# A change to a kernel

A Trainium2 kernel in Tile. Each change is traced through the code before it is run; then its result is given, and at the end why.

## The inputs

From the reference program:

~~~python
D_MODEL = 1024
BATCH = 1
SEQ = 512
DEPTH = 2
DEC_BATCH = 8
DEC_SEQ = 16
PAST_LEN = 512
CHUNK = 64
Q_BLOCK = 128
EPS = 1e-6
A_CHUNK = 128
A_GROUPS = 4
A_GROUP_DIM = 128
A_HALF = A_GROUPS * A_GROUP_DIM
B_HEADS = 8
B_KV_HEADS = 2
B_HEAD_DIM = 64
B_TOPK_MAX = 256
IDX_HEADS = 8
IDX_DIM = 32
C_HEADS = 8
C_HEAD_DIM = 64
N_BRANCH = 3
D_FF = ((8 * D_MODEL // 3 + 255) // 256) * 256
PLE_DIM = 256
IN_COLS = (2 * A_HALF + (B_HEADS + 2 * B_KV_HEADS) * B_HEAD_DIM + IDX_HEADS * IDX_DIM + IDX_DIM
           + IDX_HEADS + 3 * C_HEADS * C_HEAD_DIM + N_BRANCH * D_MODEL)
kernel_name = 'hybrid_gmlp_dsa_stickbreak_stream_step'
_drawn_inputs = setup_inputs
def setup_inputs(seed: int = 0) -> dict:
    key = jax.random.key(seed)
    ks = jax.random.split(key, 32)
    def nrm(k, shape, scale=1.0):
        return jax.random.normal(k, shape, jnp.float32) * scale
    def gain(k, shape):
        return 1.0 + nrm(k, shape, 0.01)
    return {
        'x_prompt': nrm(ks[0], (BATCH, SEQ, D_MODEL)),
        'x_sample': nrm(ks[1], (DEC_BATCH, DEC_SEQ, D_MODEL)),
        'cache_b_k': nrm(ks[2], (DEPTH, DEC_BATCH, PAST_LEN, B_KV_HEADS, B_HEAD_DIM)),
        'cache_b_v': nrm(ks[3], (DEPTH, DEC_BATCH, PAST_LEN, B_KV_HEADS, B_HEAD_DIM)),
        'cache_b_kidx': nrm(ks[4], (DEPTH, DEC_BATCH, PAST_LEN, IDX_DIM)),
        'cache_c_k': nrm(ks[5], (DEPTH, DEC_BATCH, PAST_LEN, C_HEADS, C_HEAD_DIM)),
        'cache_c_v': nrm(ks[6], (DEPTH, DEC_BATCH, PAST_LEN, C_HEADS, C_HEAD_DIM)),
        'p_prompt': nrm(ks[7], (DEPTH, BATCH, SEQ, PLE_DIM)),
        'p_sample': nrm(ks[8], (DEPTH, DEC_BATCH, DEC_SEQ, PLE_DIM)),
        'norm_mix': gain(ks[9], (DEPTH, D_MODEL)),
        'w_in': nrm(ks[10], (DEPTH, D_MODEL, IN_COLS), D_MODEL ** -0.5),
        'gate_bias': nrm(ks[11], (DEPTH, N_BRANCH * D_MODEL), 0.01),
        'a_vnorm': gain(ks[12], (DEPTH, A_HALF)),
        'a_ws': nrm(ks[13], (DEPTH, A_GROUPS, A_CHUNK, A_CHUNK), A_CHUNK ** -0.5),
        'a_bias': 1.0 + nrm(ks[14], (DEPTH, A_GROUPS, A_CHUNK), 0.1),
        'b_qnorm': gain(ks[15], (DEPTH, B_HEAD_DIM)),
        'b_knorm': gain(ks[16], (DEPTH, B_HEAD_DIM)),
        'w_br_a': nrm(ks[17], (DEPTH, A_HALF, D_MODEL), A_HALF ** -0.5),
        'w_br_b': nrm(ks[18], (DEPTH, B_HEADS * B_HEAD_DIM, D_MODEL), (B_HEADS * B_HEAD_DIM) ** -0.5),
        'w_br_c': nrm(ks[19], (DEPTH, C_HEADS * C_HEAD_DIM, D_MODEL), (C_HEADS * C_HEAD_DIM) ** -0.5),
        'w_out': nrm(ks[20], (DEPTH, D_MODEL, D_MODEL), D_MODEL ** -0.5),
        'norm_ffn': gain(ks[21], (DEPTH, D_MODEL)),
        'w_ffn_in': nrm(ks[22], (DEPTH, D_MODEL, 2 * D_FF), D_MODEL ** -0.5),
        'w_ffn_out': nrm(ks[23], (DEPTH, D_FF, D_MODEL), D_FF ** -0.5),
        'norm_ple': gain(ks[24], (DEPTH, D_MODEL)),
        'w_ple_gate': nrm(ks[25], (DEPTH, D_MODEL, D_MODEL), D_MODEL ** -0.5),
        'w_ple_proj': nrm(ks[26], (DEPTH, PLE_DIM, D_MODEL), PLE_DIM ** -0.5),
    }
def setup_inputs(seed=0):
    import zlib
    import numpy as np
    out = dict(_drawn_inputs(seed))
    spreads = {}
    factors = {'norm_mix': 4.291,
     'gate_bias': 8.0,
     'a_vnorm': 5.789,
     'b_qnorm': 8.0,
     'b_knorm': 5.454,
     'norm_ffn': 5.736,
     'norm_ple': 8.0}
    for name, (base, spread) in spreads.items():
        noise = np.random.default_rng([zlib.crc32(name.encode()), seed]).standard_normal(out[name].shape)
        drawn = base * np.exp(spread * noise) if base else spread * noise
        out[name] = __import__('jax').numpy.asarray(drawn.astype(out[name].dtype))
    for name, factor in factors.items():
        out[name] = (out[name] * factor).astype(out[name].dtype)
    return out
~~~

## The kernel

This version passes the check below. Parts that the changes do not touch are left out, as marked.

~~~python
from contextlib import ExitStack
import numpy as np
import concourse.bass as bass
import concourse.bacc as bacc
import concourse.tile as tile
from concourse import mybir
F32 = mybir.dt.float32
F32R = mybir.dt.float32r
BF = mybir.dt.bfloat16
U32 = mybir.dt.uint32
AF = mybir.ActivationFunctionType
OP = mybir.AluOpType
AX = mybir.AxisListType
PSUM = bass.MemoryType.PSUM
L = 2
D = 1024
NP, NS = 512, 128
NT = NP + NS
HN = NT // 2
KD = D // 128
# ... lines 21 to 23 left out
PAST = 512
NW = 312
N_IQ, N_IK, N_IW, N_CV, N_BV, N_ALL = 0, 256, 288, 296, 808, 936
NK = PAST + 16
NB = 8
# ... lines 29 to 35 left out
for _n, _w in (("au", 512), ("av", 512), ("bq", 512), ("bk", 128), ("bv", 128), ("iq", 256), ("ik", 32), ("iw", 8),
               ("cq", 512), ("ck", 512), ("cv", 512), ("ga", 1024), ("gb", 1024), ("gc", 1024)):
    COL[_n] = _o
    _o += _w
def _cols(name, first, n):
    return np.arange(COL[name] + first, COL[name] + first + n)
def _bq_cols(j):
    return np.concatenate([_cols("bq", 64 * j, 64), _cols("bq", 64 * (j + 4), 64)])
def _br_b_rows():
    return np.concatenate([np.r_[64 * j:64 * j + 64, 64 * (j + 4):64 * (j + 4) + 64] for j in range(4)])
def _chunk(w, ks, cols):
    return [(w, k, cols) for k in ks]
def layer_units():
    units = []
    def full(name, arg, w, cols):
        units.append((name, arg, [_chunk(w, range(KD), cols)]))
    def av(j):
        c = _cols("av", 256 * j, 256)
        units.append(("av", j, [_chunk("w_in", range(0, 4), c), _chunk("w_in", range(4, 8), c)]))
    def branch(b, c):
        ch = [_chunk("w_in", range(KD), _cols("g" + b, 128 * c, 128))]
        if c % 2 == 0:
            ch.append([("w_br_" + b, k, np.arange(128 * e, 128 * e + 128)) for e in (c, c + 1) for k in range(4)])
        units.append(("merge_" + b, c, ch))
    nb = np.concatenate([_cols("iq", 0, 256), _cols("ik", 0, 32), _cols("iw", 0, 8), _cols("cv", 0, 512), _cols("bv", 0, 128)])
# ... lines 61 to 73 stand in the diff
        branch("a", 2 * j)
        branch("a", 2 * j + 1)
    for b in "cb":
        for c in range(KD):
            branch(b, c)
    for c in range(KD):
        full("out", c, "w_out", np.arange(128 * c, 128 * c + 128))
    m0 = 0
    for gi, n in enumerate(FGROUPS):
        for m in range(n):
            lo = 128 * (m0 + m)
            units.append(("ffn", (gi, m), [_chunk("w_ffn_in", range(KD), np.arange(lo, lo + 128)),
                                          _chunk("w_ffn_in", range(KD), np.arange(DFF + lo, DFF + lo + 128))]))
        for c in range(KD):
            units.append(("ffo", (gi, c), [_chunk("w_ffn_out", range(m0, m0 + n), np.arange(128 * c, 128 * c + 128))]))
        m0 += n
    for c in range(KD):
        ch = [_chunk("w_ple_gate", range(KD), np.arange(128 * c, 128 * c + 128))]
        if c % 4 == 0:
            ch.append([("w_ple_proj", k, np.arange(128 * e, 128 * e + 128)) for e in range(c, c + 4) for k in range(2)])
        units.append(("ple", c, ch))
# ... lines 95 to 99 left out
C_ID, C_CM, C_ADM, C_CMS, C_T, C_BO, C_IND, C_PAR, C_N = 0, 128, 256, 384, 400, 416, 418, 426, 442
G_MIX, G_FFN, G_PLE, G_BIAS, G_Q, G_K, G_N = 0, 8, 16, 24, 48, 49, 50
def constants():
# ... lines 103 to 109 left out
    c[:, C_T:C_T + 16] = (p % 16)[:, None] == t[None, :]
    c[:64, C_BO] = 1.0
    c[64:, C_BO + 1] = 1.0
    c[:, C_IND:C_IND + 8] = (p // 16)[:, None] == np.arange(8)[None, :]
# ... lines 114 to 116 left out
    e = np.zeros((128, NB, 128), np.float32)
    for b in range(NB):
        e[:, b, :] = (p[:, None] // 16 == b) & same
    return c, e.reshape(128, NB * 128)
ND, NQ, NTP, NKV = 4, 1, 2, 5
RATE_I, RATE_B, RATE_C = 6, 8, 4
def body(tc, A):
    nc = tc.nc
    with ExitStack() as ex:
        cst = ex.enter_context(tc.tile_pool(name="cst", bufs=1))
        big = ex.enter_context(tc.tile_pool(name="big", bufs=1))
        wp = ex.enter_context(tc.tile_pool(name="wp", bufs=3))
        wk = ex.enter_context(tc.tile_pool(name="wk", bufs=2))
        sm = ex.enter_context(tc.tile_pool(name="sm", bufs=4))
        ps = ex.enter_context(tc.tile_pool(name="ps", bufs=1, space=PSUM))
        K = Net(tc, A, cst, big, wp, wk, sm, ps)
        for l in range(L):
            K.layer(l)
class Net:
    def __init__(self, tc, A, cst, big, wp, wk, sm, ps):
        nc = tc.nc
        self.tc, self.nc, self.A = tc, nc, A
        self.cst, self.big, self.wp, self.wk, self.sm, self.ps = cst, big, wp, wk, sm, ps
        self.con = con = cst.tile([128, C_N], F32, name="con")
        nc.gpsimd.dma_start(con, A["con"])
        self.ident = con[:, C_ID:C_ID + 128]
        self.cmask = con[:, C_CM:C_CM + 128]
        self.adm = con[:, C_ADM:C_ADM + 128]
        self.gcol = []
        for l in range(L):
            g = cst.tile([128, G_N], F32, name=f"gcol{l}")
            nc.gpsimd.dma_start(g, A["cols"][l])
            self.gcol.append(g)
        self.ones = cst.tile([128, 1], F32, name="ones")
        nc.vector.memset(self.ones, 1.0)
        self.zero = cst.tile([128, 1], F32, name="zero")
# ... lines 153 to 161 stand in the diff
        for k in range(KD):
            if k in (0, 3, 6):
                self.load_chunk()
            nc.sync.dma_start(self.x[:, k], A["xT"][:, k])
    def load_chunk(self):
        nc, i = self.nc, self.n_loaded
        self.n_loaded += 1
        w = CHW[i % NCH]
        raw = self.wp.tile([128, 1024], F32, tag="raw", name=f"raw{i}", bufs=2)
        nc.sync.dma_start(raw[:, :w], self.A["w"][i // NCH, i % NCH, :, :w])
        hi = self.wp.tile([128, 1024], F32R, tag="hi", name=f"hi{i}")
        lo = self.wp.tile([128, 1024], F32R, tag="lo", name=f"lo{i}")
        nc.scalar.activation(hi[:, :w], raw[:, :w], AF.Copy)
        nc.vector.tensor_tensor(lo[:, :w], raw[:, :w], hi[:, :w].bitcast(F32), op=OP.subtract)
        self.ready.append((hi, lo))
# ... lines 177 to 180 left out
    def rows(self, ch, first, n, rh, rl, both=False):
        nc = self.nc
        pt = [self.ps.tile([128, 512], F32, tag="d", name="pd", bufs=ND) for _ in range(2)]
        hi, lo = ch
        def one(h, k):
            sl = slice(HN * h, HN * h + HN)
            ws = slice(128 * (first + k), 128 * (first + k) + 128)
            for i, (a, b) in enumerate(((hi, rh), (hi, rl), (lo, rh))):
                nc.tensor.matmul(pt[h][:, :HN], a[:, ws], b[:, k, sl], start=(k == 0 and i == 0), stop=(k == n - 1 and i == 2))
        for u in range(2 * n):
            one(u % 2, u // 2) if both else one(u // n, u % n)
        return pt
    def token_tiles(self, ch, width, spec, xh, xl):
        nc = self.nc
        for t in range(5):
            pt = self.ps.tile([128, 512], F32, tag="d", name="pn", bufs=ND)
            i = 0
            for (hi, lo), ks in zip(ch, spec):
                for kk, k in enumerate(ks):
                    ws = slice(width * kk, width * kk + width)
                    xt = slice(128 * t, 128 * t + 128)
                    for a, b in ((xh, hi), (xl, hi), (xh, lo)):
                        nc.tensor.matmul(pt[:, :width], a[:, k, xt], b[:, ws], start=(i == 0), stop=(i == 3 * KD - 1))
                        i += 1
            yield t, pt
    def split(self, hi, lo, src):
        self.nc.scalar.activation(hi, src, AF.Copy)
        self.nc.vector.tensor_tensor(lo, src, hi.bitcast(F32), op=OP.subtract)
# ... lines 209 to 211 left out
        return self.ps.tile([128, 512], F32, tag="tp", name=name, bufs=NTP)
    def qk2(self, name):
        return self.ps.tile([128, 2, 512], F32, tag="qk", name=name, bufs=NQ)
    def norm(self, x, g0):
        nc, gl = self.nc, self.gl
        xh = self.big.tile([128, KD, NT], F32R, tag="xh", name="xh")
        xl = self.big.tile([128, KD, NT], F32R, tag="xl", name="xl")
        acc = self.wk.tile([128, NT], F32, tag="t", name="nacc")
        for k in range(KD):
            sq = acc if k == 0 else self.wk.tile([128, NT], F32, tag="t2", name="nsq", bufs=1)
            g = gl[:, g0 + k:g0 + k + 1]
            nc.scalar.activation(xh[:, k], x[:, k], AF.Copy, scale=g)
            nc.vector.scalar_tensor_tensor(xl[:, k], x[:, k], g, xh[:, k].bitcast(F32), op0=OP.mult, op1=OP.subtract)
            nc.scalar.activation(sq, x[:, k], AF.Square)
            if k:
                nc.vector.tensor_tensor(acc, acc, sq, op=OP.add)
# ... lines 228 to 231 left out
        nc.vector.tensor_scalar(rsc, cs[:, :5], 1.0 / D, EPS, op0=OP.mult, op1=OP.add)
        nc.gpsimd.tensor_tensor(rsc, rsc, self.half[:, :5], op=OP.pow)
        rs = self.wk.tile([128, NT], F32, tag="rs", name="rs", bufs=1)
        b0, b1 = self.spread(lambda t: rsc[:, t:t + 1].to_broadcast([128, 128]))
        nc.scalar.activation(rs[:, :512], b0, AF.Copy)
        nc.scalar.activation(rs[:, 512:], b1[:, :128], AF.Copy)
# ... lines 238 to 245 left out
    def scaled(self, pt, dst, n0=0):
        for h in range(2):
            sl = slice(HN * h, HN * h + HN)
            self.nc.vector.tensor_tensor(dst[:, sl], pt[h][:, :HN], self.rs[:, sl], op=OP.mult)
    def prompt_part(self, pt, dst, mul=1.0):
        rs = self.rs
        for p, sl in ((pt[0][:, :HN], slice(0, HN)), (pt[1][:, :NP - HN], slice(HN, NP))):
            self.nc.vector.scalar_tensor_tensor(dst[:, sl], p, mul, rs[:, sl], op0=OP.mult, op1=OP.mult)
    def layer(self, l):
        self.l, self.gl = l, self.gcol[l]
        self.S = S = {}
        self.si, self.sc, self.fresh, self.done = [], [], [], set()
        self.mh = self.norm(self.x, G_MIX)
        if l:
            for k in range(KD):
# ... lines 261 to 268 stand in the diff
                phase = ExitStack()
                self.at = phase.enter_context(self.tc.tile_pool(name=f"ff{l}", bufs=2))
            ch = [self.next_chunk() for _ in chunks]
            fresh, self.fresh = self.fresh, []
            getattr(self, "u_" + name)(arg, ch)
            for q, g in fresh:
                q.append(g)
            self.advance(self.si, RATE_I if "is" not in self.done else RATE_B)
# ... lines 277 to 288 stand in the diff
                cost -= next(q[0][1])
            except StopIteration:
                self.done.add(q.pop(0)[0])
    def until(self, q, name):
        while name not in self.done:
            if not q:
                q += [g for p, g in self.fresh if p is q]
                self.fresh = [f for f in self.fresh if f[0] is not q]
            self.advance(q, 1)
    def u_nb(self, j, ch):
        nc, S, A, l = self.nc, self.S, self.A, self.l
        if j == 0:
            ib = self.at.tile([128, 5 * NW + 1152], F32, tag="oh", name="ib", bufs=1)
            S["nat"] = ib[:, 0:5 * NW].rearrange("p (t n) -> p t n", t=5)
            S["iqbd"] = ib[:, 5 * NW:5 * NW + 1024].rearrange("p (j b n) -> p j b n", j=2, b=NB)
# ... lines 304 to 306 left out
            S["kst"] = ir[:, 0:512]
# ... lines 308 to 311 left out
        for t, pt in self.token_tiles(ch, NW, (range(0, 3), range(3, 6), range(6, 8)), *self.mh):
            if j == 0:
                o = S["nat"][:, t]
            elif t < 4:
                o = self.wk.tile([128, NW], F32, tag="t2", name="nbt", bufs=1)
            else:
                o = v4[:, c0 - N_CV:c0 - N_CV + NW]
            nc.scalar.activation(o, pt[:, :NW], AF.Copy, scale=self.rsc[:, t:t + 1])
            nc.gpsimd.dma_start(A["o_nb"][l, t, :, c0:c0 + NW], o)
        if j == 0:
            nc.gpsimd.tensor_copy(v4[:, 0:NW - N_CV], S["nat"][:, 4, N_CV:NW])
            self.fresh.append((self.si, ("ip", self.index_prompt())))
            self.fresh.append((self.si, ("is", self.index_sample())))
    def vpair(self, first):
        vt = self.at.tile([128, 4, 128], F32, tag="vp", name="vp")
        self.nc.gpsimd.dma_start(vt, self.A["o_nb"][self.l, 0:4, :, first:first + 128].rearrange("t p n -> p t n"))
        return vt
    def u_av(self, j, ch):
        nc, S, l = self.nc, self.S, self.l
        if j == 0:
            va = self.big.tile([128, 5120], F32, tag="m20", name="va")
            S["v"] = va[:, :2560].rearrange("p (t n) -> p t n", t=5)
            S["au"] = va[:, 2560:].rearrange("p (g n) -> p g n", g=4)
            S["vss"] = self.sm.tile([128, 2, 5], F32, tag="vss", name="vss", bufs=1)
        v, vss = S["v"], S["vss"]
        for t, pt in self.token_tiles(ch, 256, (range(0, 4), range(4, 8)), *self.mh):
            cs = slice(256 * j, 256 * j + 256)
            nc.scalar.activation(v[:, t, cs], pt[:, :256], AF.Gelu_apprx_tanh, scale=self.rsc[:, t:t + 1])
            sq = self.wk.tile([128, 256], F32, tag="t2", name="vsq", bufs=1)
            nc.scalar.activation(sq, v[:, t, cs], AF.Square, accum_out=vss[:, j, t:t + 1])
# ... lines 342 to 350 stand in the diff
            nc.vector.tensor_tensor(rv, vss[:, 0], vss[:, 1], op=OP.add)
            nc.vector.tensor_scalar(rv, rv, 1.0 / 512, EPS, op0=OP.mult, op1=OP.add)
            nc.gpsimd.tensor_tensor(rv, rv, self.half[:, :5], op=OP.pow)
            for t in range(5):
                nc.vector.scalar_tensor_tensor(v[:, t], v[:, t], rv[:, t:t + 1], vg, op0=OP.mult, op1=OP.mult)
            nc.gpsimd.dma_start(self.A["o_av"][l], v[:, 4])
    def u_au(self, g, ch):
        nc, S = self.nc, self.S
        pt = self.rows(ch[0], 0, KD, *self.mh)
        au = S["au"][:, g]
        self.scaled(pt, au)
        nc.scalar.activation(au, au, AF.Gelu_apprx_tanh)
        v, ws, bias = S["v"], S["ws"], S["bias"]
        p0, p1 = self.tp("gm0"), self.tp("gm1")
        gs = slice(128 * g, 128 * g + 128)
# ... lines 366 to 368 left out
        t = self.wk.tile([128, NT], F32, tag="t", name="gmt")
        nc.vector.tensor_tensor(t[:, :NP].rearrange("p (c i) -> p c i", c=4), p0.rearrange("p (c i) -> p c i", c=4),
                                bias[:, g][:, None, :].to_broadcast([128, 4, 128]), op=OP.add)
        nc.vector.tensor_tensor(t[:, NP:].rearrange("p (b i) -> p b i", b=NB),
                                p1[:, :128].rearrange("p (b i) -> p b i", b=NB),
                                bias[:, g, 0:16][:, None, :].to_broadcast([128, NB, 16]), op=OP.add)
        nc.vector.tensor_tensor(au, t, au, op=OP.mult)
    def bdt(self, tag):
        t = self.at.tile([128, 1024], F32, tag=tag, name=tag, bufs=1)
        self.nc.gpsimd.memset(t, 0.0)
        return t
    def u_cq(self, j, ch):
        nc, S, rs = self.nc, self.S, self.rs
        if j == 0:
            S["cqbd"] = self.bdt("cqbd").rearrange("p (j b n) -> p j b n", j=4, b=NB)
            S["cks"] = self.at.tile([128, 4, 128], F32, tag="cks", name="cks", bufs=1)
# ... lines 385 to 407 stand in the diff
        nc = self.nc
        cs = self.tp("hcs")
        for t in range(5):
            nc.tensor.matmul(cs[:, 2 * t:2 * t + 2], sq[:, 128 * t:128 * t + 128], self.con[:, C_BO:C_BO + 2],
                             start=True, stop=True)
        r = self.sm.tile([128, 10], F32, tag="hr", name="hr")
        nc.vector.tensor_scalar(r, cs[:, :10], 1.0 / div, EPS * 64 / div, op0=OP.mult, op1=OP.add)
        nc.gpsimd.tensor_tensor(dst, r.rearrange("p (t s) -> p t s", s=2),
                                self.half[:, :10].rearrange("p (t s) -> p t s", s=2), op=OP.pow)
    def u_bk(self, j, ch):
        nc, S, l, gl = self.nc, self.S, self.l, self.gl
        pt = self.rows(ch[0], 0, KD, *self.mh)
        z = self.at.tile([128, NT], F32, tag="l", name="bkz", bufs=3)
        self.scaled(pt, z)
        sq = self.wk.tile([128, NT], F32, tag="t2", name="hsq", bufs=1)
        nc.scalar.activation(sq, z, AF.Square)
        r = self.sm.tile([128, 5, 2], F32, tag="rk", name="rk", bufs=1)
        self.head_rms(sq, r, 64)
        self.fresh.append((self.si, ("bk", self.key_norm(z, r))))
    def key_norm(self, z, r):
        nc, S, l, gl = self.nc, self.S, self.l, self.gl
        rb = self.at.tile([128, 5, 2, 64], F32, tag="l", name="hrb", bufs=3)
# ... lines 430 to 443 stand in the diff
        if j == 0:
            S["bqbd"] = self.bdt("bqbd").rearrange("p (b n) -> p b n", b=NB)
            S["bvp"] = self.vpair(N_BV)
            S["rq"] = self.sm.tile([128, 5, 4, 2], F32, tag="rq", name="rq", bufs=1)
# ... lines 448 to 456 stand in the diff
            o = 64 * s + 16 * j
# ... lines 458 to 467 stand in the diff
        nc = self.nc
        o = [self.at.tile([128, 4, NT], F32R, tag=t, name=t + br, bufs=1) for t in ("oh", "ol")]
        for j in range(4):
            if br == "a":
                src = self.S["au"][:, j]
            else:
                src = self.wk.tile([128, NT], F32, tag="t", name="ot")
                nc.gpsimd.dma_start(src, self.A["s_o" + br][self.l, :, j])
            self.split(o[0][:, j], o[1][:, j], src)
        self.S["o"] = o
    def merge(self, br, c, ch):
        nc, S = self.nc, self.S
        pt = self.rows(ch[0], 0, KD, *self.mh)
        g = self.wk.tile([128, NT], F32, tag="t", name="gt")
        self.scaled(pt, g)
        gi = G_BIAS + 8 * "abc".index(br) + c
        nc.scalar.activation(g, g, AF.Sigmoid, bias=self.gl[:, gi:gi + 1])
        if c == 0:
            if br == "a":
                self.until(self.si, "is")
            if br == "c":
                self.until(self.sc, "cs")
            if br == "b":
                self.until(self.si, "bs")
            self.branch_in(br)
            if br == "a":
                S["mg"] = self.big.tile([128, KD, NT], F32, tag="m20", name="mg")
# ... lines 495 to 498 left out
        for h in range(2):
            sl = slice(HN * h, HN * h + HN)
            if br == "a":
                nc.vector.tensor_tensor(mg[:, c, sl], pb[h][:, :HN], g[:, sl], op=OP.mult)
            else:
                nc.vector.tensor_tensor(g[:, sl], pb[h][:, :HN], g[:, sl], op=OP.mult)
                nc.vector.tensor_tensor(mg[:, c, sl], mg[:, c, sl], g[:, sl], op=OP.add)
# ... lines 506 to 511 left out
    def u_out(self, c, ch):
        S = self.S
        if c == 0:
            mh = self.big.tile([128, KD, NT], F32R, tag="xh", name="mh")
            ml = self.big.tile([128, KD, NT], F32R, tag="xl", name="ml")
# ... lines 517 to 519 left out
            S["x"] = self.big.tile([128, KD, NT], F32, tag="m20", name="x")
            src = self.A["xs"] if self.l else self.A["xT"]
# ... lines 522 to 524 left out
    def addx(self, c, pt):
        x = self.S["x"]
        for h in range(2):
            sl = slice(HN * h, HN * h + HN)
            self.nc.vector.tensor_tensor(x[:, c, sl], x[:, c, sl], pt[h][:, :HN], op=OP.add)
    def u_ffn(self, a, ch):
        nc, S = self.nc, self.S
# ... lines 532 to 535 left out
        if m == 0:
            S["mid"] = [self.at.tile([128, KD, NT], F32R, tag=t, name="mid", bufs=1) for t in ("mid0", "mid1")]
        pg = self.rows(ch[0], 0, KD, *S["fx"], both=first)
        g = self.wk.tile([128, NT], F32, tag="t", name="fg")
# ... lines 540 to 542 left out
        u = self.wk.tile([128, NT], F32, tag="t2", name="fu", bufs=1)
# ... lines 544 to 549 left out
    def u_ple(self, c, ch):
        nc, S, l = self.nc, self.S, self.l
# ... lines 552 to 567 left out
        for h in range(2):
            sl = slice(HN * h, HN * h + HN)
# ... lines 570 to 582 left out
    def index_prompt(self):
        nc, S, wk = self.nc, self.S, self.wk
        nat, kst, qst, iqbd, ikr = S["nat"], S["kst"], S["qst"], S["iqbd"], S["ikr"]
# ... lines 586 to 599 left out
        for i in range(1, 4):
# ... lines 601 to 604 left out
            for hh in range(2):
# ... lines 606 to 608 left out
                qs = qst[:, 4 * hh:4 * hh + 4].rearrange("p h n -> p (h n)")
# ... lines 610 to 612 left out
            sc = self.at.tile([128, NK], F32, tag="sc", name="sc", bufs=1)
            for hp in range(4):
                qk = self.qk2("ix")
# ... lines 616 to 648 left out
        for j in range(2):
            for r in range(4):
                sl = slice(32 * r, 32 * r + 32)
# ... lines 652 to 654 left out
    def index_sample(self):
        nc, S, wk, l = self.nc, self.S, self.wk, self.l
        iqbd, ikr, iws = S["iqbd"], S["ikr"], S["iws"]
        sc = self.at.tile([128, NK], F32, tag="sc", name="scs", bufs=1)
        for b in range(NB):
            kx = self.at.tile([128, NK], F32, tag="kv", name="kx", bufs=NKV)
            nc.gpsimd.dma_start(kx[:, :PAST], self.A["kidx"][l, b])
            nc.gpsimd.tensor_copy(kx[:, PAST:], ikr[:, 16 * b:16 * b + 16])
            qk = self.qk2("ixs")
            for hf in range(2):
                for j in range(2):
                    nc.tensor.matmul(qk[64 * j:64 * j + 64, hf, :264], iqbd[:, j, b], kx[:, 264 * hf:264 * hf + 264],
                                     start=True, stop=True)
            r = self.at.tile([128, 2, 264], F32, tag="l", name="ixsr", bufs=3)
            nc.scalar.activation(r, qk[:, :, :264], AF.Relu)
            pr = slice(32 * (b // 2), 32 * (b // 2) + 32)
            if b % 2 == 0:
                r0 = r
            else:
                for hf in range(2):
                    p = self.tp("is")
                    for k, rr in ((0, r0), (1, r)):
                        nc.tensor.matmul(p[pr, :264], iws[:, k, pr], rr[:, hf], start=(k == 0), stop=(k == 1))
                    nc.scalar.activation(sc[pr, 264 * hf:264 * hf + 264], p[pr, :264], AF.Copy)
            yield 1
        k = TOPK_S
        while k > 0:
            self.topk(sc, NK, min(k, 32))
            k -= 32
            yield 4
        mbs = self.at.tile([128, NK], BF, tag="mbs", name="mbs", bufs=1)
        nc.vector.tensor_scalar(mbs, sc, TAKEN, NEG, op0=OP.not_equal, op1=OP.mult)
        S["mbs"] = mbs
        yield 1
    def turn(self, src, nt):
        nc = self.nc
        wT = self.at.tile([128, 5, 128], F32, tag="wT", name="wT")
        n4 = min(nt, 4)
        p = self.tp("tpw")
        for k in range(n4):
            self.transpose(p[:, 128 * k:128 * k + 128], src(k))
        nc.scalar.activation(wT[:, :n4], p[:, :128 * n4].rearrange("p (k n) -> p k n", n=128), AF.Copy)
        if nt > 4:
            p2 = self.tp("tpw2")
            self.transpose(p2[:, :128], src(4))
            nc.vector.tensor_copy(wT[:, 4], p2[:, :128])
        return wT
    def av_prompt(self, w, vt, o, j, i):
        nc = self.nc
        av = self.tp("av")
        for s in range(2):
            wT = self.turn(lambda k: w[:, s, 128 * k:128 * k + 128], i + 1)
            sl = slice(64 * s, 64 * s + 64)
            for k in range(i + 1):
                nc.tensor.matmul(av[sl, :128], vt[:, k, sl], wT[:, k], start=(k == 0), stop=(k == i))
        ot = self.at.tile([128, 128], F32, tag="os", name="ots", bufs=3)
        nc.vector.tensor_copy(ot, av[:, :128])
        nc.gpsimd.dma_start(o[:, j, 128 * i:128 * i + 128], ot)
    def out_sample(self, av, o, b, order):
        nc = self.nc
        at = self.at.tile([128, 128], F32, tag="os", name="at", bufs=3)
        nc.scalar.activation(at, av[:, :128], AF.Copy)
# ... lines 717 to 720 left out
        for s in range(2):
            sl = slice(64 * s, 64 * s + 64)
            nc.vector.tensor_copy(ot[sl], pv[sl, s])
        nc.gpsimd.dma_start(o[:, :, NP + 16 * b:NP + 16 * b + 16], ot)
    def suffix_product(self, a, n):
        r = a[:, n - 1::-1]
        self.nc.vector.tensor_tensor_scan(r, r, self.zero.to_broadcast([128, n]), 1.0, op0=OP.mult, op1=OP.add)
    def stick_prompt(self, j, q, k):
        nc, wk = self.nc, self.wk
        o = self.A["s_oc"][self.l]
        vt = self.vpair(N_CV + 128 * j)
        for i in range(4):
# ... lines 733 to 740 stand in the diff
                                    self.cmask[:, None, :].to_broadcast([128, 2, 128]), op=OP.add)
            nc.gpsimd.memset(g[:, :, n:n + 1], 1.0)
            nc.scalar.activation(g[:, :, :n], qk[:, :, :n], AF.Sigmoid, scale=-1.0)
            nc.scalar.activation(w[:, :, :n], qk[:, :, :n], AF.Sigmoid)
            yield 2
            for s in range(2):
                self.suffix_product(g[:, s], n)
            nc.vector.tensor_tensor(w[:, :, :n], w[:, :, :n], g[:, :, 1:n + 1], op=OP.mult)
            yield 1
# ... lines 750 to 756 stand in the diff
            bs = slice(16 * b, 16 * b + 16)
            kc = []
            for j in range(4):
                t = self.at.tile([128, NK], F32, tag="kv", name="kc", bufs=NKV)
                nc.gpsimd.dma_start(t[:, :PAST], self.A["c_k"][l, b, :, j])
                nc.gpsimd.tensor_copy(t[:, PAST:], cks[:, j, bs])
                kc.append(t)
            qk = self.qk2("czs")
            for hf in range(2):
                for j in range(4):
                    nc.tensor.matmul(qk[32 * j:32 * j + 32, hf, :264], cqbd[:, j, b], kc[j][:, 264 * hf:264 * hf + 264],
                                     start=True, stop=True)
            g = self.at.tile([128, NK + 1], F32, tag="g", name="cgs")
            w = self.at.tile([128, NK], F32, tag="l", name="cws", bufs=3)
            nc.vector.tensor_tensor(qk[:, 1, 248:264], qk[:, 1, 248:264], self.con[:, C_CMS:C_CMS + 16], op=OP.add)
            nc.gpsimd.memset(g[:, NK:], 1.0)
            nc.scalar.activation(g[:, :NK].rearrange("p (h n) -> p h n", h=2), qk[:, :, :264], AF.Sigmoid, scale=-1.0)
# ... lines 774 to 783 stand in the diff
                    vc = self.at.tile([128, NK], F32, tag="kv", name="vc", bufs=NKV)
                    nc.gpsimd.dma_start(vc[:, :512], self.A["c_v"][l, b, k])
                else:
                    vc = v4
                for j in range(4):
                    js = slice(32 * j, 32 * j + 32)
                    nc.tensor.matmul(av[js, :128], wT[:, k, js], vc[:, 128 * j:128 * j + 128], start=(k == 0), stop=(k == 4))
            self.out_sample(av, o, b, "p (j s t) -> p s j t")
            yield 2
    def dsa_prompt(self, j, q):
        nc, S, wk = self.nc, self.S, self.wk
        o = self.A["s_ob"][self.l]
        vt, k, rq = S["bvp"], S["bk"], S["rq"]
        for i in range(4):
            n = 128 * (i + 1)
            qk = self.qk2("bl")
# ... lines 800 to 807 stand in the diff
            nc.vector.tensor_scalar(st[:, 1], st[:, 0], -1.0, None, op0=OP.mult)
            for s in range(2):
                nc.scalar.activation(lg[:, s], lg[:, s], AF.Exp, bias=st[:, 1, s:s + 1], accum_out=st[:, 2, s:s + 1])
            nc.vector.reciprocal(st[:, 2], st[:, 2])
            for s in range(2):
                nc.vector.tensor_scalar(lg[:, s], lg[:, s], st[:, 2, s:s + 1], None, op0=OP.mult)
            yield 2
# ... lines 815 to 821 stand in the diff
        for s in range(2):
            nc.vector.tensor_tensor(ra[:, s], rq[:, 4, :, s][:, :, None].to_broadcast([128, 4, 16]),
                                    self.con[:, C_T:C_T + 16][:, None, :].to_broadcast([128, 4, 16]), op=OP.mult)
        p = self.tp("r2")
        nc.tensor.matmul(p[:, :8], ra.rearrange("p s j t -> p (s j t)"), self.con[:, C_IND:C_IND + 8], start=True, stop=True)
        r2 = self.sm.tile([128, 8], F32, tag="r2", name="r2", bufs=1)
        nc.vector.tensor_copy(r2, p[:, :8])
        for b in range(NB):
            bs = slice(16 * b, 16 * b + 16)
            kb = self.at.tile([128, NK], F32, tag="kv", name="kb", bufs=NKV)
            nc.gpsimd.dma_start(kb[:, :PAST], self.A["b_k"][l, b])
# ... lines 833 to 843 stand in the diff
            nc.vector.tensor_scalar(st[:, 1:2], st[:, 0:1], r2[:, b:b + 1], -1.0, op0=OP.mult, op1=OP.mult)
# ... lines 845 to 854 stand in the diff
                    sl = slice(64 * s, 64 * s + 64)
                    nc.tensor.matmul(av[sl, :128], wT[:, k, sl], vb[:, k] if k < 4 else v4[:, 512:], start=(k == 0), stop=(k == 4))
            self.out_sample(av, o, b, "p (s j t) -> p s j t")
            yield 2
def host(inputs):
    f = {k: np.asarray(v) for k, v in inputs.items()}
    a = {}
    x = np.concatenate([f["x_prompt"].reshape(NP, D), f["x_sample"].reshape(NS, D)], 0)
    a["xT"] = x.T.reshape(KD, 128, NT).transpose(1, 0, 2)
    p = np.concatenate([f["p_prompt"].reshape(L, NP, 256), f["p_sample"].reshape(L, NS, 256)], 1)
    a["pT"] = p.transpose(0, 2, 1).reshape(L, 2, 128, NT).transpose(0, 2, 1, 3)
    ws = {n: f[n] for n in ("w_in", "w_br_a", "w_br_b", "w_br_c", "w_out", "w_ffn_in", "w_ffn_out", "w_ple_gate", "w_ple_proj")}
# ... lines 867 to 886 left out
    for b in range(NB):
# ... lines 888 to 892 left out
    a["b_k"] = f["cache_b_k"].reshape(L, NB, PAST, 128).transpose(0, 1, 3, 2)
    a["b_v"] = f["cache_b_v"].reshape(L, NB, PAST, 128)
    a["c_k"] = f["cache_c_k"].reshape(L, NB, PAST, 4, 128).transpose(0, 1, 4, 3, 2)
    a["c_v"] = f["cache_c_v"].reshape(L, NB, 4, 128, 512)
    a["con"], a["esel"] = constants()
    return {k: np.ascontiguousarray(v) for k, v in a.items()}
OUT_SHAPES = {"o_y": (128, KD, NT), "o_bk": (L, 128, NT), "o_ck": (L, 4, 128, NT), "o_nb": (L, 5, 128, N_ALL),
              "o_av": (L, 128, 512)}
SCRATCH = {"xs": (128, KD, NT), "s_ob": (L, 128, 4, NT), "s_oc": (L, 128, 4, NT)}
def unpack(r):
    y = r["o_y"].transpose(2, 1, 0).reshape(NT, D)
    bk = r["o_bk"].transpose(0, 2, 1)
    ck = r["o_ck"].transpose(0, 3, 1, 2).reshape(L, NT, 512)
    nb = r["o_nb"].reshape(L, NT, N_ALL)
    kx, cv, bv = nb[:, :, N_IK:N_IW], nb[:, :, N_CV:N_BV], nb[:, :, N_BV:]
    def two(a, heads):
        w = a.shape[-1] // heads if heads else a.shape[-1]
        t = (heads, w) if heads else (w,)
        return (a[:, :NP].reshape(L, 1, NP, *t), a[:, NP:].reshape(L, NB, 16, *t))
    parts = [two(bk, 2), two(bv, 2), two(kx, 0), two(ck, 8), two(cv, 8)]
    out = (y[:NP].reshape(1, NP, D), y[NP:].reshape(NB, 16, D), *[q[0] for q in parts], *[q[1] for q in parts],
           r["o_av"].reshape(L, NB, 16, 512))
    return tuple(np.ascontiguousarray(o) for o in out)
def build(arrays):
    nc = bacc.Bacc("TRN2", target_bir_lowering=False, num_devices=1)
    A = {}
    for n, v in arrays.items():
        A[n] = nc.dram_tensor(n, v.shape, mybir.dt.from_np(v.dtype), kind="ExternalInput").ap()
    for n, s in OUT_SHAPES.items():
        A[n] = nc.dram_tensor(n, s, F32, kind="ExternalOutput").ap()
    for n, s in SCRATCH.items():
        A[n] = nc.dram_tensor(n, s, F32, kind="Internal").ap()
    with tile.TileContext(nc) as tc:
        body(tc, A)
# ... lines 927 to 933 left out
~~~

## The check

Each version is built for the chip and then run in the instruction-level simulator with its race detector on. The run must end, and the outputs must be finite and agree with the reference within bounds. A version can fail by a data race, a semaphore race, a deadlock, NaN or inf, wrong values, a read of memory that it has not written, or a refusal by the build. The simulator fills memory that was never written with NaN and refuses most reads of bytes that still belong to an earlier tile. Tile gives a tile its slot at its first write; tiles of one tag take their slots in the order in which the code first writes them, while other ready work may be reordered; a deadlock over slots is found when the kernel is built. The race detector takes semaphore waits and drains, with what follows from them, as order. Queue order serves between TensorE's matmuls and transposes, except in the row-tile case below; on another engine it does not order a compute instruction's write after an earlier compute instruction's read, whatever the distance. It also counts as data races, when nothing orders them, two engines on one PSUM bank and 32-partition quadrant, reads included; two matmuls from different row tiles of one tiling mode into one bank and quadrant; and two Pool instructions in which different Q7 cores both read or both write the same 16 partitions, the cores being counted from each operand's start partition. A wait on an engine's compute instruction covers its earlier compute instructions. Most reads of SBUF or PSUM bytes last written under another tensor's name are refused, padding included.

## Change 1, to the kernel above

~~~diff
--- before.py
+++ after.py
@@ -61,13 +61,14 @@
     for j in range(3):
         c = nb[NW * j:NW * j + NW]
         units.append(("nb", j, [_chunk("w_in", r, c) for r in (range(0, 3), range(3, 6), range(6, 8))]))
+    def au(j):
+        full("au", j, "w_in", _cols("au", 128 * j, 128))
+    between = [[av, (0, 1)], [au, (0, 1)], [au, (2, 3)], [None, ()]]
     for j in range(4):
         full("cq", j, "w_in", _cols("cq", 128 * j, 128))
         full("ck", j, "w_in", _cols("ck", 128 * j, 128))
-        if j < 2:
-            av(j)
-    for j in range(4):
-        full("au", j, "w_in", _cols("au", 128 * j, 128))
+        for g in between[j][1]:
+            between[j][0](g)
     full("bk", 0, "w_in", _cols("bk", 0, 128))
     for j in range(4):
         full("bq", j, "w_in", _bq_cols(j))
@@ -153,9 +154,6 @@
         nc.vector.memset(self.zero, 0.0)
         self.half = cst.tile([128, 16], F32, name="half")
         nc.vector.memset(self.half, -0.5)
-        self.wnz = cst.tile([128, NB, 128], F32, name="wnz")
-        nc.gpsimd.memset(self.wnz, 0.0)
-        self.esel = None
         self.n_loaded = 0
         self.ready = []
         self.x = big.tile([128, KD, NT], F32, tag="m20", name="x0")
@@ -261,8 +259,6 @@
                 self.nc.gpsimd.dma_start(self.A["xs"][:, k], self.x[:, k])
         phase = ExitStack()
         self.at = phase.enter_context(self.tc.tile_pool(name=f"at{l}", bufs=2))
-        if l == 0:
-            self.consts_late()
         for name, arg, chunks in UNITS:
             if name == "ffn" and arg == (0, 0):
                 phase.close()
@@ -277,12 +273,16 @@
             self.advance(self.sc, RATE_C)
         phase.close()
         self.x = S["x"]
-    def consts_late(self):
-        nc = self.nc
-        self.esel = self.cst.tile([128, NB, 128], BF, name="esel")
-        est = self.at.tile([128, NB * 128], F32, tag="l", name="est", bufs=3)
-        nc.gpsimd.dma_start(est, self.A["esel"])
-        nc.gpsimd.tensor_copy(self.esel.rearrange("p b n -> p (b n)"), est)
+    def new_keys(self):
+        t = self.at.tile([128, 128], F32, tag="wz", name="wz", bufs=1)
+        self.nc.gpsimd.memset(t, 0.0)
+        return t
+    def batch_rows(self, b):
+        t = self.at.tile([128, 8, 16], BF, tag="es", name="es")
+        nc, con = self.nc, self.con
+        nc.gpsimd.tensor_scalar(t, con[:, C_T:C_T + 16][:, None, :].to_broadcast([128, 8, 16]),
+                                con[:, C_IND + b:C_IND + b + 1], None, op0=OP.mult)
+        return t.rearrange("p h t -> p (h t)")
     def advance(self, q, cost):
         while q and cost > 0:
             try:
@@ -342,9 +342,9 @@
         if j == 1:
             ws = self.at.tile([128, 2, 4, 128], F32, tag="bqbd", name="ws", bufs=1)
             nc.gpsimd.dma_start(ws.rearrange("p a g n -> p (a g n)"), self.A["gm"][l, :, 0:1024])
-            bias = self.at.tile([128, 4, 128], F32, tag="bq", name="gbias")
+            bias = self.at.tile([128, 4, 128], F32, tag="bklo", name="gbias", bufs=1)
             nc.gpsimd.dma_start(bias.rearrange("p g n -> p (g n)"), self.A["gm"][l, :, 1024:1536])
-            vg = self.at.tile([128, 512], F32, tag="bq", name="vgain")
+            vg = self.wk.tile([128, 512], F32, tag="t2", name="vgain", bufs=1)
             nc.gpsimd.dma_start(vg, self.A["gm"][l, :, 1536:2048])
             S["ws"], S["bias"] = ws, bias
             rv = self.sm.tile([128, 5], F32, tag="rv", name="rv", bufs=1)
@@ -385,23 +385,50 @@
         pt = self.rows(ch[0], 0, KD, *self.mh, both=(j == 0))
         if j > 1:
             self.until(self.sc, ("c", j - 2))
-        q = self.at.tile([128, NP], F32, tag="cq", name="cqt")
-        self.prompt_part(pt, q, 0.125)
+        z = self.wk.tile([128, NT], F32, tag="t", name="cqz")
+        self.prompt_part(pt, z, 0.125)
+        S["cq"] = self.stack_q(z)
         for s in range(2):
             sl = slice(64 * s, 64 * s + 64)
             nc.vector.scalar_tensor_tensor(S["cqbd"][sl, j, :, 16 * s:16 * s + 16],
                                            pt[1][sl, NP - HN:HN].rearrange("p (b t) -> p b t", b=NB), 0.125,
                                            rs[sl, NP:].rearrange("p (b t) -> p b t", b=NB), op0=OP.mult, op1=OP.mult)
-        S["cq"] = q
+    def stack_q(self, z):
+        nc = self.nc
+        q = self.at.tile([128, 2, NP], F32R, tag="qs", name="qs")
+        for s in range(2):
+            a, b = slice(64 * s, 64 * s + 64), slice(64 - 64 * s, 128 - 64 * s)
+            nc.scalar.activation(q[a, s], z[a, :NP], AF.Copy)
+            nc.vector.tensor_tensor(q[b, s], z[a, :NP], q[a, s].bitcast(F32), op=OP.subtract)
+        return q
+    def stack_k(self, z, tag):
+        nc = self.nc
+        k = self.at.tile([128, 2, NP], F32R, tag=tag + "kst", name="ks", bufs=1)
+        kl = self.at.tile([128, NP], F32R, tag=tag + "klo", name="kl", bufs=1)
+        for s in range(2):
+            a, b = slice(64 * s, 64 * s + 64), slice(64 - 64 * s, 128 - 64 * s)
+            nc.scalar.activation(k[a, s], z[a, :NP], AF.Copy)
+            nc.gpsimd.tensor_copy(k[b, s], z[a, :NP])
+            nc.vector.tensor_tensor(kl[a], z[a, :NP], k[a, s].bitcast(F32), op=OP.subtract)
+        return k, kl
+    def logits(self, out, q, k, i, s, n):
+        ks, kl = k
+        n = max(n, 256)
+        a = slice(64 * s, 64 * s + 64)
+        qs = slice(128 * i, 128 * i + 128)
+        self.nc.tensor.matmul(out[:, :n], q[:, s, qs], ks[:, s, :n], start=True, stop=False)
+        self.nc.tensor.matmul(out[:, :n], q[a, s, qs], kl[a, :n], start=False, stop=True)
     def u_ck(self, j, ch):
         nc, S, rs, l = self.nc, self.S, self.rs, self.l
         pt = self.rows(ch[0], 0, KD, *self.mh)
-        k = self.at.tile([128, NP], F32, tag="ck", name="ckt")
+        if j > 0:
+            self.until(self.sc, ("c", j - 1))
+        k = self.wk.tile([128, NT], F32, tag="t", name="ckz")[:, :NP]
         self.prompt_part(pt, k)
         nc.vector.tensor_tensor(S["cks"][:, j], pt[1][:, NP - HN:HN], rs[:, NP:], op=OP.mult)
         nc.gpsimd.dma_start(self.A["o_ck"][l, j, :, :NP], k)
         nc.gpsimd.dma_start(self.A["o_ck"][l, j, :, NP:], S["cks"][:, j])
-        self.fresh.append((self.sc, (("c", j), self.stick_prompt(j, S["cq"], k))))
+        self.fresh.append((self.sc, (("c", j), self.stick_prompt(j, S["cq"], self.stack_k(k, "c")))))
         if j == 3:
             self.fresh.append((self.sc, ("cs", self.stick_sample())))
     def head_rms(self, sq, dst, div):
@@ -430,14 +457,14 @@
         nc.gpsimd.tensor_copy(rb.rearrange("p t s d -> p (t s) d"),
                               r.rearrange("p t s -> p (t s)")[:, :, None].to_broadcast([128, 10, 64]))
         b0, b1 = self.spread(lambda t: rb[:, t].rearrange("p s d -> p (s d)"))
-        k = self.at.tile([128, NP], F32, tag="bk", name="bkt", bufs=1)
         ks = self.at.tile([128, NS], F32, tag="bks", name="bks", bufs=1)
         nc.vector.scalar_tensor_tensor(z[:, :NP], z[:, :NP], gl[:, G_K:G_K + 1], b0, op0=OP.mult, op1=OP.mult)
         nc.vector.scalar_tensor_tensor(ks, z[:, NP:], gl[:, G_K:G_K + 1], b1[:, :128], op0=OP.mult, op1=OP.mult)
+        k = rb.rearrange("p t s d -> p (t s d)")[:, :NP]
         nc.vector.tensor_scalar(k, z[:, :NP], gl[:, G_Q:G_Q + 1], None, op0=OP.mult)
         nc.gpsimd.dma_start(self.A["o_bk"][l, :, :NP], z[:, :NP])
         nc.gpsimd.dma_start(self.A["o_bk"][l, :, NP:], ks)
-        S["bk"], S["bks"] = k, ks
+        S["bk"], S["bks"] = self.stack_k(k, "b"), ks
         yield 1
     def u_bq(self, j, ch):
         nc, S, rs, gl = self.nc, self.S, self.rs, self.gl
@@ -448,9 +475,9 @@
         pt = self.rows(ch[0], 0, KD, *self.mh)
         if j > 1:
             self.until(self.si, ("b", j - 2))
-        q = self.at.tile([128, NP], F32, tag="bq", name="bqt")
+        z = self.wk.tile([128, NT], F32, tag="t", name="bqz")
+        q, zs = z[:, :NP], z[:, NP:]
         self.prompt_part(pt, q)
-        zs = self.at.tile([128, NS], F32, tag="zs", name="zs", bufs=1)
         nc.vector.tensor_tensor(zs, pt[1][:, NP - HN:HN], rs[:, NP:], op=OP.mult)
         for s in range(2):
             sl = slice(64 * s, 64 * s + 64)
@@ -458,10 +485,9 @@
             nc.vector.tensor_scalar(S["bqbd"][sl, :, o:o + 16], zs[sl].rearrange("p (b t) -> p b t", b=NB),
                                     gl[sl, G_Q:G_Q + 1], None, op0=OP.mult)
         sq = self.wk.tile([128, NT], F32, tag="t2", name="hsq", bufs=1)
-        nc.scalar.activation(sq[:, :NP], q, AF.Square)
-        nc.scalar.activation(sq[:, NP:], zs, AF.Square)
+        nc.scalar.activation(sq, z, AF.Square)
         self.head_rms(sq, S["rq"][:, :, j], 1)
-        self.fresh.append((self.si, (("b", j), self.dsa_prompt(j, q))))
+        self.fresh.append((self.si, (("b", j), self.dsa_prompt(j, self.stack_q(q)))))
         if j == 3:
             self.fresh.append((self.si, ("bs", self.dsa_sample())))
     def branch_in(self, br):
@@ -733,8 +759,7 @@
             n = 128 * (i + 1)
             qk = self.qk2("cz")
             for s in range(2):
-                sl = slice(64 * s, 64 * s + 64)
-                nc.tensor.matmul(qk[:, s, :n], q[sl, 128 * i:128 * i + 128], k[sl, :n], start=True, stop=True)
+                self.logits(qk[:, s], q, k, i, s, n)
             g = self.at.tile([128, 2, 513], F32, tag="g", name="cg")
             w = self.at.tile([128, 2, 512], F32, tag="l", name="cw", bufs=3)
             nc.vector.tensor_tensor(qk[:, :, n - 128:n], qk[:, :, n - 128:n],
@@ -750,7 +775,7 @@
             self.av_prompt(w, vt, o, j, i)
             yield 1
     def stick_sample(self):
-        nc, S, wk, l, wnz = self.nc, self.S, self.wk, self.l, self.wnz
+        nc, S, wk, l = self.nc, self.S, self.wk, self.l
         o = self.A["s_oc"][l]
         cqbd, cks, v4 = S["cqbd"], S["cks"], S["v4"]
         for b in range(NB):
@@ -774,10 +799,11 @@
             nc.scalar.activation(w.rearrange("p (h n) -> p h n", h=2), qk[:, :, :264], AF.Sigmoid)
             yield 2
             self.suffix_product(g, NK)
-            nc.vector.tensor_tensor(wnz[:, b, bs], w[:, PAST:], g[:, PAST + 1:], op=OP.mult)
+            wz = self.new_keys()
+            nc.vector.tensor_tensor(wz[:, bs], w[:, PAST:], g[:, PAST + 1:], op=OP.mult)
             nc.vector.tensor_tensor(w[:, :PAST], w[:, :PAST], g[:, 1:PAST + 1], op=OP.mult)
             yield 1
-            wT = self.turn(lambda k: w[:, 128 * k:128 * k + 128] if k < 4 else wnz[:, b], 5)
+            wT = self.turn(lambda k: w[:, 128 * k:128 * k + 128] if k < 4 else wz, 5)
             av = self.tp("avs")
             for k in range(5):
                 if k < 4:
@@ -800,8 +826,7 @@
             lg = self.at.tile([128, 2, 512], F32, tag="l", name="blg", bufs=3)[:, :, :n]
             st = self.sm.tile([128, 3, 2], F32, tag="st", name="st")
             for s in range(2):
-                sl = slice(64 * s, 64 * s + 64)
-                nc.tensor.matmul(qk[:, s, :n], q[sl, 128 * i:128 * i + 128], k[sl, :n], start=True, stop=True)
+                self.logits(qk[:, s], q, k, i, s, n)
             for s in range(2):
                 nc.vector.tensor_tensor_reduce(out=lg[:, s], in0=qk[:, s, :n], in1=S["mb"][i], scale=rq[:, i, j, s:s + 1],
                                                scalar=INADM, op0=OP.add, op1=OP.max, accum_out=st[:, 0, s:s + 1])
@@ -815,7 +840,7 @@
             self.av_prompt(lg, vt, o, j, i)
             yield 2
     def dsa_sample(self):
-        nc, S, wk, l, wnz = self.nc, self.S, self.wk, self.l, self.wnz
+        nc, S, wk, l = self.nc, self.S, self.wk, self.l
         o = self.A["s_ob"][l]
         bqbd, bks, mbs, v4, rq = S["bqbd"], S["bks"], S["mbs"], S["v4"], S["rq"]
         ra = self.at.tile([128, 2, 4, 16], F32, tag="os", name="ra", bufs=3)
@@ -833,11 +858,12 @@
             nc.gpsimd.tensor_copy(kb[:, PAST:], bks[:, bs])
             vb = self.at.tile([128, 4, 128], F32, tag="kv", name="vbs", bufs=NKV)
             nc.gpsimd.dma_start(vb, self.A["b_v"][l, b].rearrange("(k p) n -> p k n", p=128))
+            es = self.batch_rows(b)
             qk = self.qk2("bls")
             for hf in range(2):
                 hs = slice(264 * hf, 264 * hf + 264)
                 nc.tensor.matmul(qk[:, hf, :264], bqbd[:, b], kb[:, hs], start=True, stop=False)
-                nc.tensor.matmul(qk[:, hf, :264], self.esel[:, b], mbs[:, hs], start=False, stop=True)
+                nc.tensor.matmul(qk[:, hf, :264], es, mbs[:, hs], start=False, stop=True)
             st = self.sm.tile([128, 3], F32, tag="st", name="sts")
             lg = self.at.tile([128, NK], F32, tag="l", name="blgs", bufs=3)
             nc.vector.tensor_reduce(st[:, 0:1], qk[:, :, :264], axis=AX.XY, op=OP.max)
@@ -845,10 +871,11 @@
             nc.scalar.activation(lg.rearrange("p (h n) -> p h n", h=2), qk[:, :, :264], AF.Exp, bias=st[:, 1:2],
                                  scale=r2[:, b:b + 1], accum_out=st[:, 2:3])
             nc.vector.reciprocal(st[:, 2:3], st[:, 2:3])
-            nc.vector.tensor_scalar(wnz[:, b, bs], lg[:, PAST:], st[:, 2:3], None, op0=OP.mult)
+            wz = self.new_keys()
+            nc.vector.tensor_scalar(wz[:, bs], lg[:, PAST:], st[:, 2:3], None, op0=OP.mult)
             nc.vector.tensor_scalar(lg[:, :PAST], lg[:, :PAST], st[:, 2:3], None, op0=OP.mult)
             yield 2
-            wT = self.turn(lambda k: lg[:, 128 * k:128 * k + 128] if k < 4 else wnz[:, b], 5)
+            wT = self.turn(lambda k: lg[:, 128 * k:128 * k + 128] if k < 4 else wz, 5)
             av = self.tp("avb")
             for k in range(5):
                 for s in range(2):
~~~

### Trace

1. The hunks in order.
 - Unit order: both `av` units follow `ck` 0, `au` 0-1 follow `ck` 1, `au` 2-3 follow `ck` 2.
 - Constructor: `wnz` (4 KiB) goes.
 - Layer and helpers: `consts_late` and `esel` go; `new_keys` (tag `wz`, bufs 1) and `batch_rows` (tag `es`, bufs 2) come.
 - `u_av`: `gbias` moves to tag `bklo`, `vgain` to `t2`.
 - `u_cq`/`u_ck`: z tiles in `t`; `stack_q` (tag `qs`, `[128,2,512]`, bufs 2), `stack_k` (`ckst`, `cklo`), `logits`, and a new `until`.
 - `key_norm`: k becomes a view of `rb`; then `bkst`, `bklo`.
 - `u_bq`: q and zs become views of one `t` tile.
 - The prompt generators call `logits`; the sample generators use `wz` and `es`.

2. Unit order. `au` reads `S["v"]`, `S["ws"]`, `S["bias"]`, all set in the two `av` units. `between[0]` is `av, (0, 1)`, so both precede `au` 0. `between[3]` loops over `()`, so `None` is never called. The weights' packing lies partly in omitted lines; the unit list itself has the same entries, reordered.

3. Do the borrowed tags collide? `gbias` sits in `bklo`. The next writer is `stack_k(k, "b")` inside `key_norm`, created in `u_bk`, after `au` 3. `ws` in `bqbd` is followed by `bdt("bqbd")` in `u_bq(0)`, also later. `vgain` in `t2` (one slot) is written after the last `vsq` and read by the five `scalar_tensor_tensor` lines; there is no yield and no other `t2` tile between. These close.

4. Arithmetic of `logits`. For s=0, `q[0:64]` holds the rounded q and `q[64:128]` the remainder; `ks` holds k on both halves. The K=128 matmul gives qhi·k + qlo·k, and the second adds qhi·klo on partitions 0:64. For s=1, a is 64:128 and b is 0:64, symmetrically. Only qlo·klo is dropped. A small difference between the Pool copy's rounding and ScalarE's would touch only the qlo product. `rows` relies on the same three products.

5. Bytes read. `q[a,s]` and `q[b,s]` cover 128 partitions for each s; `ks` likewise; `kl[a]` for both s covers all. At i=0, n becomes 256, within the 512 written columns and within one bank. Columns past n stay unread, as consumers take `:n`. In `cqz` columns 512:640 are unwritten, but `stack_q` takes `:NP`. In `bqz`, `prompt_part` fills 0:512 and `zs` fills 512:640 before `Square` reads all of z.

6. Legality and PSUM. Both matmul operands are F32R, starting at 0 or 64. The subtracts have both inputs on partitions a, so they are not the two-quadrant form the Trainium skill warns of on the VectorE page; only the output is on b. Do row tiles conflict? s=0 uses bank 0 and row tile 0, s=1 bank 1 and row tile 64; the K=128 matmul is another tiling mode. The first has `start=True`, the second `start=False`, over the same columns, one group per bank. The PSUM page of the Trainium skill has start clear the whole 2 KiB bank, and no other group is open there.

7. Pool cores. `tensor_copy(k[b, s], z[a, :NP])` shifts partitions. The two copies write `k[64:128, 0]` and `k[0:64, 1]`, disjoint bytes; later copies into the same slot keep the same core assignment. In `key_norm`, Pool writes `rb` on all partitions, VectorE overwrites the view, then Pool reads it. The VectorE write depends on the Pool write and the PE reads, and the Pool copy depends on VectorE, so the cores meet only across semaphores. `wz` is memset by Pool over all partitions each time, the same cores.

8. Slots of `ckst`/`cklo` (bufs 1). `u_ck(j)` runs `until(self.sc, ("c", j - 1))` first. `c0` is appended after the next unit, so it is queued by `ck` 1. All earlier readers are emitted before the write. Closed.

9. Slots of `qs`: cq0, cq1, cq2, cq3, bq0..bq3. cq2 waits for c0, cq3 for c1. c2 is done at `ck` 3, so bq0 takes that slot. Can bq1 be starved, since c3 is never waited for? c3 is queued after `u_bk`; its yields are 2+1+1 per i, and `RATE_C` is 4. So i=0, 1, 2 are emitted in units bk, bq0, bq1, and i=3 in unit bq2 after `advance(self.si, …)`. When `stack_q` of bq1 is emitted, cq3 and bq0 hold both slots.

10. Is that a cycle? In `u_bq(2)`, `until(self.si, ("b", 0))` emits all of b0. b0 reads bq0 and none of bq1, so bq0's slot frees. The Tile scheduler allocates from a free pool, so bq1 takes that slot. b1 is in the local `fresh` then, so it starts only after `u_bq(2)`; its first `qk` matmul needs bq1, which now has a slot. c3's i=3 follows in `qk` order, frees cq3, and bq2 takes that slot. bq3 waits for b1. No cycle under a free pool; a fixed rotation would give bq1 the slot of cq3 and close one. This stays the main doubt.

11. The `t` tag (2 slots) meanwhile: bq1's z is held until its `stack_q`; bq2's z uses the slot bq0's z left. b0's printed lines need no `t` tile. Closed for the printed lines; parts of `index_prompt` are omitted.

12. `wz` (bufs 1) shared by both sample generators: can one suspend holding it while the other passes its own turn? Stick yields 2, 1, 2 per b: budget 4 goes 2, 1, -1, so each unit ends after a whole b. cs starts at unit bq3, where c3's StopIteration leaves the budget at 4; with eight batches it ends at the seventh merge_a unit. `dsa_sample` yields 2 and 2; with `RATE_B` 8 each unit takes two whole b. `dsa_prompt` costs 16, so alignment holds through b1..b3. Neither is suspended mid-batch at a switch.

13. `batch_rows`: `C_T` is (p%16 == t) and `C_IND + b` is (p//16 == b), so the product has a 1 at column 16h+t for rows of batch b. The old table ANDs (p//16 == b) with `same`, whose definition is omitted; column order `64 * s + 16 * j` plus t needs exactly t = p%16. Values 0 and 1 are exact in BF16. The operands are SBUF, legal for Pool.

14. `wz` bytes: memset covers `[128,128]`, VectorE writes `wz[:, bs]`, and the transpose reads all of it. Only batch b's new keys are nonzero, as with `wnz[:, b]`.

15. Space, per partition. Removed: 4096+2048 (wnz, esel), cq 4096, ck 4096, bk 2048, bq 4096, zs 512: 20992. Added: qs 8192, ckst 4096, cklo 2048, bkst 4096, bklo 2048, wz 512, es 512: 21504. Growth is 512 bytes; the total cannot be formed, as tiles in omitted lines count.

16. `key_norm` view: `spread` reads `rb` through PE before VectorE writes k, a tracked write-after-read. The `l` tag still sees z and `rb`, with `est` gone.

17. Weighing: no certain fault. The riskiest new access is the first write of bq1's `qs`, closed by `until(self.si, ("b", j - 2))` with free-pool slots. Next come the 512 bytes of growth. The forecast is a pass.

Verdict before the run: it passes the check (chance of passing: 75 in 100).

### Result

The version passed the check.

## Why change 1 passed

A near version deadlocked:

~~~text
DeadlockException: Deadlock detected!
Tile cg_1417 (needed by I-1420, InstMemset from kernel.py::768) is waiting for a slot of tag 'g' of pool 'at0' (bufs=2); all of that tag's slots are held by cg_1088, cg_1301.
Tile kx_2225 (needed by I-2226, InstDMACopy from kernel.py::688) is waiting for a slot of tag 'kv' of pool 'at0' (bufs=5); all of that tag's slots are held by kx_2159, kx_2169, kx_2187, kx_2197, kx_2215.
Tile bqbd_2764 (needed by I-2765, InstMemset from kernel.py::378) is waiting for a slot of tag 'bqbd' (without tag= or offset=, a tile's tag is its name) of pool 'at0' (bufs=1); all of that tag's slots are held by ws_1263.
[cut]
~~~

From that version to this one (the hunks that bear on the fault; 4 others are left out):

~~~diff
--- before.py
+++ after.py
@@ -404,6 +404,6 @@
     def stack_k(self, z, tag):
         nc = self.nc
-        k = self.at.tile([128, 2, NP], F32R, tag=tag + "ks", name="ks", bufs=1)
-        kl = self.at.tile([128, NP], F32R, tag=tag + "kl", name="kl", bufs=1)
+        k = self.at.tile([128, 2, NP], F32R, tag=tag + "kst", name="ks", bufs=1)
+        kl = self.at.tile([128, NP], F32R, tag=tag + "klo", name="kl", bufs=1)
         for s in range(2):
             a, b = slice(64 * s, 64 * s + 64), slice(64 - 64 * s, 128 - 64 * s)
~~~

The place most easily broken is the tag that `stack_k` builds from its argument. It now asks for `tag + "kst"` and `tag + "klo"`, giving `ckst`, `cklo`, `bkst` and `bklo`. Among the printed tags only `bklo` is shared, by `gbias`, whose readers in the `au` units come earlier.

The near version used `tag + "ks"`: `cks` and `bks`. `cks` is the one-slot tag of `S["cks"]`, which `u_ck` writes just before calling `stack_k(k, "c")` and which `stick_sample` still reads. The new `ks` could not get its slot until those reads finished. They stand behind `stick_prompt` in the `qk` and `g` tags, and `stick_prompt` needs `ks`. That is a cycle. `bks` repeats it with `S["bks"]`, read by `dsa_sample`.

The message, cut short, names neither tag. It shows `cg_1417` waiting behind `cg_1088` and `cg_1301`, with `kx_2225` and `bqbd_2764` also stuck. These are likely queues behind the `cks` wait. The rule, from the check's text and the code, is that tiles of one tag share its slots and are first written in code order.

The reuse of `ckst` and `cklo` from one `j` to the next holds by `until(self.sc, ("c", j - 1))`. A build deadlock gives no program, so the near version has no chip run.

The trace in hindsight. The outcome was right, but of the names that `stack_k` builds only `bklo` was compared with the other tags. Step 8 settled `ckst` reuse without asking whether another tile bears the tag.

Step 9, "i=0, 1, 2 are emitted in units bk, bq0, bq1", is false: `branch("a", 2 * j)` is indented inside the `bq` loop, so c3 runs in bk, bq0, merge_a 0 and merge_a 1.

Step 10's "`until(self.si, ("b", 0))` emits all of b0" and "a fixed rotation would … close one" are false: c3 and b0 are emitted before bq1 and bq2 respectively. Its claim that b1 "starts only after `u_bq(2)`" is false too, since b1 is queued in merge_a 2 and runs there and in merge_a 3. Step 17's "closed by `until(self.si, ("b", j - 2))`" rests on the same wrong order.

Step 11's "bq2's z uses the slot bq0's z left" omits four `gt` tiles. Step 12's "cs starts at unit bq3" should be bq1; its conclusion holds.

Steps 2, 11, 13 and 15 met left-out lines. The pass settles slots and space.

To carry over. When a helper builds a pool tag from an argument, expand every resulting name and compare it with the tags of tiles still live. When a slot argument rests on unit order, read the loop indentation first.
